# A change to a kernel

A Trainium2 kernel in Tile. Each change is traced through the code before it is run; then its result is given, and at the end why.

## The inputs

From the reference program:

~~~python
D_MODEL = 1024
BATCH = 1
SEQ = 1024
DEPTH = 1
CONV_CH = D_MODEL
CONV_WIDTH = 31
N_HEADS = 16
HEAD_DIM = 64
ATTN_DIM = N_HEADS * HEAD_DIM
DILATION_GROUPS = ((128, 1), (512, 4), (2048, 16))
ATTN_BLOCK = 128
D_FF = 2816
FFN_CONV_WIDTH = 3
EPS = 1e-6
SPLITS = (2 * CONV_CH, 2 * CONV_CH + ATTN_DIM, 2 * CONV_CH + 2 * ATTN_DIM, 2 * CONV_CH + 3 * ATTN_DIM)
IN_COLS = 2 * CONV_CH + 3 * ATTN_DIM + 2 * D_MODEL
kernel_name = "hybrid_conformer_conv_dilated_attn_block"
_drawn_inputs = setup_inputs
def setup_inputs(seed: int = 0) -> dict:
    key = jax.random.key(seed)
    ks = jax.random.split(key, 18)
    f32 = jnp.float32
    def nrm(k, shape, scale):
        return jax.random.normal(k, shape, f32) * scale
    return {
        'x': nrm(ks[0], (BATCH, SEQ, D_MODEL), 1.0),
        'norm1_g': 1.0 + nrm(ks[1], (DEPTH, D_MODEL), 0.1),
        'w_in': nrm(ks[2], (DEPTH, D_MODEL, IN_COLS), D_MODEL ** -0.5),
        'gate_b': nrm(ks[3], (DEPTH, 2 * D_MODEL), 0.02),
        'conv_w': nrm(ks[4], (DEPTH, CONV_WIDTH, CONV_CH), CONV_WIDTH ** -0.5),
        'conv_b': nrm(ks[5], (DEPTH, CONV_CH), 0.02),
        'conv_norm_g': 1.0 + nrm(ks[6], (DEPTH, CONV_CH), 0.1),
        'w_conv_out': nrm(ks[7], (DEPTH, CONV_CH, D_MODEL), CONV_CH ** -0.5),
        'q_norm_g': 1.0 + nrm(ks[8], (DEPTH, HEAD_DIM), 0.1),
        'k_norm_g': 1.0 + nrm(ks[9], (DEPTH, HEAD_DIM), 0.1),
        'w_attn_out': nrm(ks[10], (DEPTH, ATTN_DIM, D_MODEL), ATTN_DIM ** -0.5),
        'w_out': nrm(ks[11], (DEPTH, D_MODEL, D_MODEL), D_MODEL ** -0.5),
        'norm2_g': 1.0 + nrm(ks[12], (DEPTH, D_MODEL), 0.1),
        'w_up': nrm(ks[13], (DEPTH, D_MODEL, 2 * D_FF), D_MODEL ** -0.5),
        'ffn_conv_w': nrm(ks[14], (DEPTH, FFN_CONV_WIDTH, 2 * D_FF), FFN_CONV_WIDTH ** -0.5),
        'ffn_conv_b': nrm(ks[15], (DEPTH, 2 * D_FF), 0.02),
        'w_down': nrm(ks[16], (DEPTH, D_FF, D_MODEL), D_FF ** -0.5),
    }
def setup_inputs(seed=0):
    import zlib
    import numpy as np
    out = dict(_drawn_inputs(seed))
    spreads = {}
    factors = {'gate_b': 8.0, 'conv_b': 4.126, 'q_norm_g': 4.121, 'k_norm_g': 3.58, 'ffn_conv_b': 4.043}
    for name, (base, spread) in spreads.items():
        noise = np.random.default_rng([zlib.crc32(name.encode()), seed]).standard_normal(out[name].shape)
        drawn = base * np.exp(spread * noise) if base else spread * noise
        out[name] = __import__('jax').numpy.asarray(drawn.astype(out[name].dtype))
    for name, factor in factors.items():
        out[name] = (out[name] * factor).astype(out[name].dtype)
    return out
~~~

## The kernel

This version passes the check below. Parts that the changes do not touch are left out, as marked.

~~~python
# ... lines 1 to 4 stand in the diff
import concourse.bass as bass
import concourse.bacc as bacc
import concourse.tile as tile
from concourse import mybir
from concourse.bass_utils import run_bass_kernel_spmd
from concourse.masks import make_identity
from concourse._compat import with_exitstack
F32 = mybir.dt.float32
F32R = mybir.dt.float32r
AF = mybir.ActivationFunctionType
ALU = mybir.AluOpType
# ... lines 16 to 18 left out
P = 128
D = 1024
T = 1024
KT = D // P
H = 16
DH = 64
DFF = 2816
FT = DFF // P
CW = 31
# ... lines 28 to 30 left out
WARM = 7
FRONT = (0, 1, 0, 0, 0, 0, 1, 1)
BEHIND = (0, 1, 0, 2, 2, 0, 1, 1)
BACK = 12
READ = 5
DEEP = 2
NEAR_END = 4
VALUES = 6
COPIES = (-1, 0, 1)
APART = (2, 3, 4, 5, 6)
# ... lines 41 to 47 stand in the diff
C_CW = 0
C_CB = C_CW + KT * CW
C_CG = C_CB + KT
C_GB = C_CG + KT
C_FW = C_GB + 2 * KT
C_FB = C_FW + 2 * FT * FW
C_QG = C_FB + 2 * FT
C_KG = C_QG + 1
C_N = C_KG + 1
@with_exitstack
def block_kernel(ctx: ExitStack, tc: tile.TileContext, x, xT, x0, g2, pack, mask,
                 w_first, w_ch, w_qkv, w_co, w_ao, w_o, w_up, w_down, out):
    nc = tc.nc
    act, dve, pool, pe, sp = nc.scalar, nc.vector, nc.gpsimd, nc.tensor, nc.sync
    cst = ctx.enter_context(tc.tile_pool(name="cst", bufs=1))
    wp = ctx.enter_context(tc.tile_pool(name="wp", bufs=1))
    psB = ctx.enter_context(tc.tile_pool(name="psB", bufs=4, space=PSUM))
    pairs_cm = tc.tile_pool(name="psA", bufs=2, space=PSUM)
    psA = [pairs_cm.__enter__()]
    dr = ctx.enter_context(tc.tile_pool(name="dr", bufs=1, space=DRAM))
    def big_ps(name):
        return psA[0].tile([P, T], F32, tag="A", name=name)
    def bank_ps(name):
        return psB.tile([P, 512], F32, tag="B", name=name)
    pk = cst.tile([P, C_N], F32, name="pk")
# ... lines 73 to 77 left out
    def split(hi, lo, src):
        act.activation(hi, src, AF.Copy)
        dve.tensor_tensor(out=lo, in0=src, in1=hi.bitcast(F32), op=ALU.subtract)
    def stage(src, name):
        raw = wp.tile([P, 1024], F32, tag="raw", bufs=4, name=f"raw_{name}")
        sp.dma_start(raw.rearrange("p (a b) -> p a b", a=src.shape[1]) if len(src.shape) == 3 else raw, src)
# ... lines 84 to 89 left out
    def wpiece(src, name, raw=None):
        raw = stage(src, name) if raw is None else raw
# ... lines 92 to 99 left out
    def gemm_half(o, w, actT, half):
        hi, lo = w
        ah, al = actT[0][half], actT[1][half]
        for k in range(KT):
# ... lines 104 to 106 left out
            yield
# ... lines 108 to 128 left out
    def spill(dst, src):
        sp.dma_start(dst.bitcast(F32), src.bitcast(F32))
    def fetch(dst, src):
        sp.dma_start(dst.bitcast(F32), src.bitcast(F32))
    dq, dk = ([dr.tile([P, 2, 4, T], F32R, name=f"{n}{i}") for i in range(2)] for n in ("dq", "dk"))
    dv = [dr.tile([T, 8, P], F32R, name=f"dv{i}") for i in range(2)]
    db12 = [dr.tile([P, 4, 512], F32R, name=f"db12_{i}") for i in range(2)]
    dgate = [dr.tile([P, T], F32, name=f"dgate{i}") for i in range(16)]
    da = dr.tile([P, KT, T], F32, name="da")
    dya = [dr.tile([P, T], F32, name=f"dya{i}") for i in range(8)]
    do_ = dr.tile([KT, 2, P, T], F32, name="do")
    dff = [dr.tile([P, T], F32, name=f"dff{i}") for i in range(FT)]
# ... lines 141 to 145 left out
    count = [0, 0, 0]
    marks = [0, 0]
    def ask_piece(hi, lo, src):
        pieces.append((hi, lo, src, count[2]))
        count[0] += 1
    half_done, highs = [], []
    def piece_low():
        while half_done:
            hi, lo, src = half_done.pop(0)
            dve.tensor_tensor(out=lo, in0=src, in1=hi.bitcast(F32), op=ALU.subtract)
            count[1] += 1
    def piece_high(age=0):
        if pieces and count[2] - pieces[0][3] >= age:
            hi, lo, src, _ = pieces.popleft()
            highs.append(act.activation(hi, src, AF.Copy))
            half_done.append((hi, lo, src))
# ... lines 162 to 165 left out
    def side_steps(hT, da, firsts, seconds):
# ... lines 167 to 175 left out
        def ask_conv(half, k):
# ... lines 177 to 179 left out
            marks[half] = count[0]
        def gate(c, half):
            def go(w):
# ... lines 183 to 189 left out
                steps = gemm_half(gp, w, hT, half)
                for _ in range(KT - 1):
                    yield next(steps)
                next(steps)
                sg = cst.tile([P, 512], F32, tag="f2", bufs=2, name=f"gs_{c}_{half}")
                act.activation(sg, gp, AF.Copy)
                sp.dma_start(dgate[c][:, half * 512 : half * 512 + 512], sg)
                yield
            uses.append((w_ch[16 + c], f"gt{c}", go))
        def conv_out(c, half):
            def go(w):
# ... lines 201 to 203 left out
                steps = gemm_half(yp, w, aT, half)
                for _ in range(KT - 1):
                    yield next(steps)
                next(steps)
                ya = cst.tile([P, 512], F32, tag="f2", bufs=2, name=f"ya_{c}_{half}")
                act.activation(ya, yp, AF.Copy)
                sp.dma_start(dya[c][:, half * 512 : half * 512 + 512], ya)
                yield
            uses.append((w_co[c], f"co{c}", go))
# ... lines 213 to 224 left out
        src = {n: w for w, n, _ in uses}
        last = {n: i for i, (_, n, _) in enumerate(uses)}
        got = {}
        for i, (_, n, go) in enumerate(uses):
            while len(got) < min(len(keys), keys.index(n) + 3):
# ... lines 230 to 233 left out
                got[keys[k]] = w, count[0]
# ... lines 235 to 237 left out
            while count[1] < need:
                one_piece()
            yield from go(w)
    def load_split(dst, src, half, name, ks=range(0, KT, 2)):
# ... lines 242 to 247 left out
    hb1_cm = tc.tile_pool(name="hb1", bufs=1, side="right", reuse_waits="tile")
# ... lines 249 to 253 left out
    pT_cm = tc.tile_pool(name="phT", bufs=1, side="right", reuse_waits="tile")
    pT = pT_cm.__enter__()
    p1_cm = tc.tile_pool(name="ph1", bufs=1)
    p1 = p1_cm.__enter__()
    if True:
# ... lines 259 to 265 left out
        xt_ = [[rooms4[i - 2] if i > 1 and not half else
                p1.tile([P, CW - 1 + T], F32, tag="apad", bufs=9, name=f"xT{half}_{i}") for i in range(4)]
               for half in range(2)]
        xts = [[t[:, 0 if i or half else KT :][:, 0:T].rearrange("p (a b) -> p a b", a=2) for i, t in enumerate(ts)]
# ... lines 270 to 273 left out
        raw0 = [wp.tile([P, 1024], F32, tag="raw", bufs=4, name=f"raw_gv{n}") for n in range(4)]
        def first_weights(k):
            for i, c in enumerate(sides(k)):
                sp.dma_start(of_piece(raw0, k)[:, c],
                             w_first[k].rearrange("p c -> (p c)").rearrange("(i p c) -> i p c", i=len(sides(k)), p=P)[i])
        for k in range(KT):
            if k:
                sp.dma_start(xk(0, k), xT[0, k])
            else:
                sp.dma_start(xt_[0][0][:, 0 : KT + 512], x0)
            first_weights(k)
        xn = [None] * 8
        def natural(tt):
            xn[tt] = rooms[tt - 2] if tt > 1 else p1.tile([P, CW - 1 + T], F32, tag="apad", bufs=9, name=f"xn_{tt}")[:, 0:T]
            return sp.dma_start(xn[tt], x[tt * P : (tt + 1) * P, :])
        for tt in range(4, 8):
            natural(tt)
        for i in range(4):
            sp.dma_start(xts[1][i], xT[1, 2 * i : 2 * i + 2].rearrange("k p t -> p k t"))
        for tt in range(2):
# ... lines 294 to 299 left out
        st1 = p1.tile([P, 2, 8], F32, name="st1")
        fr = p1.tile([P, 8], F32R, name="fr")
        ones_r = p1.tile([P, P], F32R, name="ones_r")
        def squares(tt):
            act.activation(xn[tt], xn[tt], AF.Square, accum_out=st1[:, 0, tt : tt + 1])
# ... lines 305 to 313 left out
        def diagonals(half):
            c = slice(4 * half, 4 * half + 4)
            dgs[half] = [p1.tile([P, 527], F32R, tag="csum", bufs=1, name=f"dg_{half}")[:, 0:512],
                         p1.tile([P, T], F32R, tag="sqacc", bufs=1, name=f"dgl_{half}")[:, 0:512]]
# ... lines 318 to 325 left out
        def high(half, k, scale=None):
            kw = {} if scale is None else {"scale": scale}
            act.activation(hT[0][half][:, k, :], xk(half, k), AF.Copy, **kw)
# ... lines 329 to 343 left out
        def first_split(k):
            raw, hi, lo = (of_piece(t, k) for t in (raw0, *wfirst))
            for c in sides(k):
                act.activation(hi[:, c], raw[:, c], AF.Copy)
# ... lines 348 to 356 left out
        apad = []
        turns = lambda t: t.rearrange("p (m s) -> p s m", s=2)
        apad_room = []
        def padded(c):
            a = p1.tile([P, CW - 1 + T], F32, tag="apad", bufs=9, name=f"apad_{c}")
            apad_room.append(a)
            apad.append(a.rearrange("p (s m) -> p s m", s=2))
            pool.memset(apad[c][:, :, 0:15], 0.0)
        def gated(c, half, raw):
            if half == 0:
                padded(c)
            a = apad[c][:, :, 15 + half * 256 : 15 + half * 256 + 256]
# ... lines 369 to 378 left out
        def banks(c, half, big):
# ... lines 380 to 382 left out
            else:
                glu0[c, half] = [bank_ps(f"glu{n}_{c}_{half}") for n in "gv"]
# ... lines 385 to 387 left out
        with tc.manual_schedule(engines={ENG.Activation, ENG.DVE, ENG.PE}):
# ... lines 389 to 391 left out
            act.activation(bias2, ones[:, 0:KT], AF.Copy)
            act.activation(ones_r, ones, AF.Copy)
# ... lines 394 to 399 left out
            for tt in range(4, 8):
                squares(tt)
# ... lines 402 to 412 left out
            with tc.issue_after(last_x.ins):
                sp.dma_start(pk, pack)
# ... lines 415 to 417 left out
            for k in range(KT):
                high(1, k)
                if 1 < k < 6:
                    squares(k - 2)
# ... lines 422 to 432 left out
            rows[0] = p1.tile([P, T], F32, tag="sqacc", bufs=1, name="rb")[:, 0:512]
            act.activation(rows[0], spread0, AF.Copy)
            pair(1, 1, b, HH + HL + LH, 0)
            glu0[1, 1].append(bank_ps("gluv_1_1"))
# ... lines 437 to 441 left out
            for k in range(KT):
# ... lines 443 to 448 left out
                elif k == 2:
                    w2.append(wpiece(w_ch[2], "v2", raw2[1]))
                elif k == 4:
                    gated(1, 1, False)
        behind_norm = ctx.enter_context(ExitStack())
        behind_norm.enter_context(tc.issue_after(settled1.ins))
        dve.tensor_tensor(out=qkg, in0=pk[:, C_QG : C_QG + 1], in1=pk[:, C_KG : C_KG + 1], op=ALU.mult)
        dve.tensor_scalar(qkg, qkg, DH ** -0.5, None, op0=ALU.mult)
        behind_norm.close()
        for i in range(2):
            spill(db12[i], hT[i][1][:, 0:4, :])
        sqacc = p1.tile([P, T], F32, tag="sqacc", bufs=1, name="sqacc")
        taps = pk[:, C_CW : C_CW + KT * CW].rearrange("p (c j) -> p c j", c=KT)
        both = p1.tile([P, KT, 16], F32, name="both")
# ... lines 463 to 491 stand in the diff
                dve.tensor_tensor(out=acc[:, 512:], in0=s_, in1=acc[:, 0:512], op=ALU.subtract)
                yield
# ... lines 494 to 559 stand in the diff
            for _ in range(n):
                pulled[0] += next(steps, 7) != 7
            if n==400: print("PULLED", pulled, file=sys.stderr)
            if n==400: pulled[0]=-9999
        def conv_factors():
            pss = conv_banks[2]
            for tt in range(8):
                pe.matmul(pss[:, tt : tt + 1], sqacc[:, tt * P : (tt + 1) * P], ones[:, 0:1], start=True, stop=True)
            rs8 = p1.tile([P, 8], F32, name="crs8")
            cs8 = p1.tile([P, 8], F32, name="css8")
            rstd_of(rs8, pss[:, 0:8], D, cs8)
            return rs8
        def conv_diagonal(rs8):
            room = pq[:, 0:T]
# ... lines 574 to 576 left out
            conv_acc.append(room)
        def conv_spread():
            dgs = conv_acc[8].rearrange("p (a b) -> p a b", a=8)
            for tt in range(8):
# ... lines 581 to 583 left out
                if tt % 4 == 3:
                    dve.tensor_copy(sqacc[:, (tt // 4) * 512 : (tt // 4) * 512 + 512], psr)
        def conv_result(c):
            ct = conv_acc[c]
            dve.tensor_tensor(out=ct, in0=ct, in1=sqacc, op=ALU.mult)
            ordered = conv_acc[c - 1]
            act.activation(turns(ordered), ct.rearrange("p (s m) -> p s m", s=2), AF.Silu,
                           scale=pk[:, C_CG + c : C_CG + c + 1])
# ... lines 592 to 595 left out
        sub, add = ALU.subtract, ALU.add
# ... lines 597 to 616 left out
            s = raws[n][2] = wp.tile([P, 1024], F32, tag="raw", bufs=4, name=f"gs_{n}")
# ... lines 618 to 629 left out
        def begun(n):
            c11[n] = cst.tile([P, 512], F32, tag="f2", bufs=2, name=f"c11_{n}")
            act.activation(c11[n], xz[n][:, 0:512], AF.Copy)
            tt_(c11[n], xz[n][:, 512:1024], c11[n], add)
            if n < len(GLU):
                act.activation(c11[n], c11[n], AF.Sigmoid)
            else:
                sp.dma_start(dgate[PAIRS[n][0] - 16][:, 0:512], c11[n])
        half_of = lambda c, half: apad[c][:, :, 15 + half * 256 : 15 + half * 256 + 256]
# ... lines 639 to 641 left out
        with tc.issue_after(settled1.ins), tc.manual_schedule(engines=hand):
            padded(2)
            gv = [big_ps(f"glu{n}_2") for n in "gv"]
# ... lines 645 to 667 left out
            pq = p1.tile([P, CW - 1 + T], F32, tag="apad", bufs=9, name="pq")
# ... lines 669 to 674 left out
            for n, (a, b) in enumerate(PAIRS):
                X = xz[n][:, 0:512]
                Y = spare_bank
                (sh, sl), (gh, gl) = pw[n]["s12"], pw[n]["s3"]
                inner = 0 < n < N - 1
                glu = n < len(GLU)
                if n + 2 < N:
                    load(n + 2, 0)
                if n + 1 < N:
                    load(n + 1, 1)
                parts(n, "s4", "s4")
                if n == 0:
                    begun(1)
                    for i in range(2):
                        tt_(xts[1][2 + i], xts[0][2 + i], xts[1][2 + i], sub)
                if inner:
# ... lines 691 to 706 stand in the diff
                    sp.dma_start(dgate[b - 16][:, 512:1024], p5)
                if n + 1 < N:
                    sums(n + 1)
# ... lines 710 to 725 stand in the diff
                else:
                    c21 = cst.tile([P, 512], F32, tag="f2", bufs=2, name=f"c21_{n}")
                    act.activation(c21, X, AF.Copy)
                    sp.dma_start(dgate[b - 16][:, 0:512], c21)
                if inner:
# ... lines 731 to 737 stand in the diff
                    def last_v1(c=b):
                        act.activation(c12, c12, AF.Sigmoid)
                        dve.tensor_tensor(out=half_of(c, 1), in0=turns(p5), in1=turns(c12), op=ALU.mult)
                else:
                    sp.dma_start(dgate[a - 16][:, 512:1024], c12)
        for i in range(2):
            fetch(b12[i], db12[i])
        pT_cm.__exit__(None, None, None)
        def qkv_head(ch, tt, ps):
            kind, g8 = ch % 3, ch // 3
            psv = ps.rearrange("p (h d) -> p h d", h=8)
            if kind == 2:
                vt = p1a.tile([P, 1024], F32R, tag="t4", bufs=4, name=f"v_{ch}_{tt}").rearrange("p (h s d) -> p h s d", h=8, s=2)
                split(vt[:, :, 0, :], vt[:, :, 1, :], psv)
                spill(dv[g8][tt * P : (tt + 1) * P], vt.rearrange("p h s d -> p h (s d)"))
                return None
            sq = p1a.tile([P, 512], F32, tag="sq", bufs=2, name=f"sq_{ch}_{tt}")
            ss = p1a.tile([P, 8], F32, tag="ss8", bufs=2, name=f"ss8_{ch}_{tt}")
            rs = p1a.tile([P, 8], F32, tag="rs8", bufs=2, name=f"rs8_{ch}_{tt}")
            act.activation(sq, ps, AF.Square)
            dve.tensor_reduce(out=ss, in_=sq.rearrange("p (h d) -> p h d", h=8), axis=AX.X, op=ALU.add)
            rstd_of(rs, ss, DH, ss)
            qn = p1a.tile([P, 512], F32, tag="qn", bufs=3, name=f"qn_{ch}_{tt}")
            for h in range(8):
                act.activation(qn[:, h * DH : h * DH + DH], psv[:, h, :], AF.Copy, scale=rs[:, h : h + 1])
            return ch, tt, qn
        def qkv_tail(ch, tt, qn):
            kind, g8 = ch % 3, ch // 3
            pt = turn_banks[tt % 2]
            for j in range(4):
                pe.transpose(pt[:, j * P : (j + 1) * P], qn[:, j * P : (j + 1) * P], ident)
            qh = p1a.tile([P, 512], F32R, tag="qh", bufs=2, name=f"qh_{ch}_{tt}")
            ql = p1a.tile([P, 512], F32R, tag="ql", bufs=2, name=f"ql_{ch}_{tt}")
            if kind == 0:
                act.activation(qh, pt, AF.Copy, scale=qkg)
                dve.scalar_tensor_tensor(out=ql, in0=pt, scalar=qkg, in1=qh.bitcast(F32),
                                         op0=ALU.mult, op1=ALU.subtract)
            else:
                split(qh, ql, pt)
            dst = dq if kind == 0 else dk
            for s, t in ((0, qh), (1, ql)):
                spill(dst[g8][:, s, :, tt * P : (tt + 1) * P], t.rearrange("p (a b) -> p a b", a=4))
# ... lines 780 to 787 stand in the diff
        slots = [[wp.tile([P, 1024], F32R, tag=f"w{a}", bufs=4, name=f"qkv_{a}{i}") for a in ("hi", "lo")]
                 for i in range(4)]
        slots.append([p1a.tile([P, 1024], F32R, name=f"qkv_{a}4") for a in ("hi", "lo")])
        def qkv_piece(ch, j):
            piece = slots[(4 * ch + j) % 5]
            split(*piece, wqkv[ch][j])
            return [t.rearrange("p (a b) -> p a b", a=2) for t in piece]
        last = 48
        banks_, sums_, norms_ = {}, {}, {}
        wnow = []
        def head_sums(n):
            ch, tt = divmod(n, 8)
            ps = banks_[n]
            if ch % 3 == 2:
                psv = ps.rearrange("p (h d) -> p h d", h=8)
                vt = p1a.tile([P, 1024], F32R, tag="t4", bufs=4, name=f"v_{ch}_{tt}").rearrange("p (h s d) -> p h s d", h=8, s=2)
                split(vt[:, :, 0, :], vt[:, :, 1, :], psv)
                spill(dv[ch // 3][tt * P : (tt + 1) * P], vt.rearrange("p h s d -> p h (s d)"))
                return
            sq = p1a.tile([P, 512], F32, tag="sq", bufs=2, name=f"sq_{ch}_{tt}")
            ss = p1a.tile([P, 8], F32, tag="ss8", bufs=2, name=f"ss8_{ch}_{tt}")
            rs = p1a.tile([P, 8], F32, tag="rs8", bufs=2, name=f"rs8_{ch}_{tt}")
            act.activation(sq, ps, AF.Square)
            dve.tensor_reduce(out=ss, in_=sq.rearrange("p (h d) -> p h d", h=8), axis=AX.X, op=ALU.add)
            rstd_of(rs, ss, DH, ss)
            sums_[n] = rs
        def head_norm(n):
            if n not in sums_:
                return
            psv = banks_[n].rearrange("p (h d) -> p h d", h=8)
            qn = norms_[n] = p1a.tile([P, 512], F32, tag="qn", bufs=3, name=f"qn_{n}")
            for h in range(8):
                act.activation(qn[:, h * DH : h * DH + DH], psv[:, h, :], AF.Copy, scale=sums_[n][:, h : h + 1])
        def head_turn(n):
            if n not in norms_:
# ... lines 823 to 828 stand in the diff
                ch, tt = divmod(n, 8)
                kind, g8 = ch % 3, ch // 3
                if tt == 0 and n:
                    wnow = wnext
# ... lines 833 to 842 stand in the diff
                    rs8 = conv_factors()
                if n == TAIL_AT + 3:
                    conv_diagonal(rs8)
                if n == TAIL_AT + 4:
                    conv_spread()
                head_sums(n)
                for c in range(*RESULTS.get(n, (0, 0))):
                    conv_result(c)
                head_turn(n - 2)
# ... lines 852 to 874 stand in the diff
    p2b_cm = tc.tile_pool(name="ph2b", bufs=1, side="right", reuse_waits="tile")
    p2b = p2b_cm.__enter__()
    if True:
        gates = side_steps(hT, da, (), LATE)
        vals = {}
        laid = {}
        def ready2(tag, shape, dt, bufs, name):
            return laid.pop(tag) if tag in laid else p2b.tile(shape, dt, tag=tag, bufs=bufs, name=name)
        def values(h):
            v = p2b.tile([P, 8, P], F32R, tag="v", bufs=2, name=f"v_{h}")
            fetch(v, dv[h // 8].rearrange("(t p) h d -> p h t d", p=P)[:, h % 8])
            vf = p2b.tile([P, 4, P], F32R, tag="vf", bufs=2, name=f"vf_{h}")
            fetch(vf, dv[h // 8][0:512].rearrange("(j r) h d -> j h r d", r=4)[:, h % 8])
# ... lines 888 to 893 left out
        def by_residue(h, n):
            t = tiles[h][0][:, 512:] if n == 0 else tiles[h][n][:, 0:512]
# ... lines 896 to 900 left out
        def least(pt, s, m, nm):
            dve.tensor_tensor_reduce(out=pt, in0=s, in1=m, scale=-1.0, scalar=3e38,
                                     op0=ALU.add, op1=ALU.min, accum_out=nm)
        def score_bank(at, name):
            return (psH.tile([P, 512], F32, tag="S", name=name) if at % 2 else
                    psH.tile([P, T], F32, tag="A", name=name)[:, 0:512])
        def score(h, tiles, units):
            q, kh, kl, m = tiles
            made = []
            if units == ("far",):
                return score_far(h, m)
            s = score_bank(at_[0], f"s_{h}_{units[0]}")
            tag, size = "p" + "".join(map(str, units)), sum((i + 1 - lowest(i)) * P for i in units)
            whole = ready2(tag, [P, size], F32, 2, f"{tag}_{h}")
            at = 0
            for i in units:
# ... lines 917 to 921 left out
                pts[h, i] = whole[:, c], st
                made.append((s[:, c], m[:, 512 - c.stop + c.start : 512], *pts[h, i]))
            for sc, mc, pt, st in made:
                least(pt, sc, mc, st[:, 0:1])
            return [u[2:] for u in made]
        def score_far(h, m):
            s = psH.tile([P, T], F32, tag="A", name=f"s_{h}_far").rearrange("p (r a j) -> p r a j", r=4, a=2)
            whole = ready2("pf", [P, 512], F32, 2, f"pf_{h}").rearrange("p (r j) -> p r j", r=4)
# ... lines 930 to 932 left out
            dve.tensor_tensor(out=whole, in0=s[:, :, 1], in1=m[:, 512:640].unsqueeze(1).to_broadcast([P, 4, P]), op=ALU.add)
            for r in range(4):
                pts[h, "far", r] = whole[:, r], own[h][:, 1, r]
                least(whole[:, r], s[:, r, 0], whole[:, r], own[h][:, 1, r, 0:1])
            return [pts[h, "far", r] for r in range(4)]
        def powers(pt, st):
            act.activation(pt, pt, AF.Exp, bias=st[:, 0:1], scale=-1.0, accum_out=st[:, 1:2])
# ... lines 940 to 948 left out
        def near_to_far(h):
            for i in range(4):
                queued[:] = [sp.dma_start(other[h][32 * i : 32 * i + 32, 1], own[h][:, 0, i])]
        def far_out(h):
            sp.dma_start(dstat[h % 2], own[h][:, 1])
        def far_to_near(h):
            with tc.issue_after(queued[0].ins):
                sp.dma_start(other[h][:, 0], dstat[h % 2].rearrange("(i a) r s -> (a r) i s", i=4))
        def compare(h):
            f = ready2("both", [P, 2, 4], F32, 2, f"both_{h}")
# ... lines 959 to 972 left out
        def flip(h, half, group):
# ... lines 974 to 979 left out
            if group == ("far",):
                for r in range(4):
                    turn(r, pts[h, "far", r][0])
                    uses.append((("far", r), slice(r * P, (r + 1) * P)))
                c = slice(0, 512)
            else:
                used = []
                for kt in group:
# ... lines 988 to 993 left out
                    uses.append(((kt, slice((q0 - 4 * half) * P, (q1 - 4 * half) * P)), cols))
                    used.append(cols)
# ... lines 996 to 998 left out
            act.activation(runs(ph[:, c]), order(pp[:, c]), AF.Copy)
# ... lines 1000 to 1017 left out
        def result(h, half):
# ... lines 1019 to 1021 left out
            read_out[h, half] = act.activation(tmp.rearrange("p (i a r) -> p i a r", i=4, r=4),
                                               o.rearrange("p (i r a) -> p i a r", i=4, r=4), AF.Copy)
            sp.dma_start(do_[h // 2].rearrange("i (d r) t -> (i d) r t", r=2)[:, h % 2, cs], tmp)
        def fill(n):
            for _ in range(n):
                next(gates, None)
        hb2, o_sums, o_highs, settled_o = [], [], [], []
        def o_fetch(half, k):
            cs = slice(half * 512, half * 512 + 512)
            part = lambda i: do_[k : k + 2, i, :, cs].rearrange("k p t -> p k t")
            raw = stage(part(0), f"o_{half}{k}").rearrange("p (a b) -> p a b", a=2)
            hi, lo = (oT[i][half][:, k : k + 2, :] for i in range(2))
            fetch(lo, part(1))
            return raw, hi, lo
        def o_step(new):
            if o_highs:
                raw, hi, lo = o_highs.pop()
                settled_o.append(dve.tensor_tensor(out=lo, in0=raw, in1=hi.bitcast(F32), op=ALU.subtract))
            if o_sums:
                raw, hi, lo = o_sums.pop()
                act.activation(hi, raw, AF.Copy)
                o_highs.append((raw, hi, lo))
            if new:
                raw, hi, lo = new.pop(0)
                dve.tensor_tensor(out=raw, in0=raw, in1=lo.bitcast(F32), op=ALU.add)
                o_sums.append((raw, hi, lo))
        SCORES = (((3,), (2,), (1,), (0,)), (("far",), (7,), (6,), (4, 5)))
        slots = [(h, half, n) for h in range(H) for half in range(2) for n in range(4)]
        pts = {}
        late, done = [], None
        for tag, n, dt, bufs in (("pf", 512, F32, 2), ("p7", 512, F32, 2), ("p6", 384, F32, 2), ("p45", 512, F32, 2),
                                 ("p3", 512, F32, 2), ("p2", 384, F32, 2), ("p1", 256, F32, 2), ("p0", 128, F32, 2),
# ... lines 1054 to 1056 left out
        with tc.manual_schedule(engines={ENG.Activation, ENG.DVE, ENG.PE, ENG.Pool}):
# ... lines 1058 to 1060 left out
            for at in range(len(slots) + BACK + 1):
                count[2] += 1
                cur = slots[at] if at < len(slots) else None
                front, behind = (FRONT[at % 8], BEHIND[at % 8] + (START[at] if at < BACK else 0)) if cur else TAIL
                new = []
                if cur is not None:
# ... lines 1067 to 1090 left out
                while len(pend) > (DEEP if at < len(slots) + NEAR_END else 1):
                    for w in pend.pop(0):
                        done = weigh(*w) or done
                late = []
                if done is not None:
                    result(*done)
                    done = None
# ... lines 1098 to 1107 left out
                if at == len(slots):
                    p2_cm.__exit__(None, None, None)
                    hb2.append(ctx.enter_context(tc.tile_pool(name="hb2a", bufs=1, reuse_waits="tile")))
# ... lines 1111 to 1128 left out
    psA[0] = ctx.enter_context(tc.tile_pool(name="psA2", bufs=2, space=PSUM, reuse_waits="tile"))
    hb2.append(ctx.enter_context(tc.tile_pool(name="hb2b", bufs=1, reuse_waits="tile")))
    def hb2_tile(shape, dt, tag, name):
        return hb2[int(tag[3])].tile(shape, dt, tag=tag, name=name)
    p3_cm = tc.tile_pool(name="ph3", bufs=1, reuse_waits="tile")
    p3 = p3_cm.__enter__()
    if True:
# ... lines 1136 to 1145 left out
        sp.dma_start(gb2, bass.AP(tensor=g2.tensor, offset=g2.offset, ap=[[0, P], [1, D]]))
# ... lines 1147 to 1257 left out
        for tt in range(8):
# ... lines 1259 to 1267 left out
        for tt in range(4):
# ... lines 1269 to 1287 left out
            s = wp.tile([P, 1024], F32, tag="raw", bufs=4, name=f"s12_{f}")
# ... lines 1289 to 1310 left out
        sub, add = ALU.subtract, ALU.add
# ... lines 1312 to 1316 left out
        with tc.manual_schedule(engines={ENG.Activation, ENG.DVE, ENG.PE}):
# ... lines 1318 to 1343 left out
            t1 = [view(wp.tile([P, 1024], F32, tag="raw", bufs=4, name=f"cb_t1_{i}")) for i in range(2)]
            xc = wp.tile([P, 1024], F32, tag="raw", bufs=4, name="xc")
            hb1_cm.__exit__(None, None, None)
            p4r_cm = tc.tile_pool(name="ph4r", bufs=1, side="right", reuse_waits="tile")
# ... lines 1348 to 1369 left out
            p4_cm = tc.tile_pool(name="ph4", bufs=1, reuse_waits="tile")
# ... lines 1371 to 1394 left out
            X, Z = xz0[:, 0:512], xz0[:, 512:1024]
# ... lines 1396 to 1418 left out
    if True:
        def up_end(f, u):
            for part in range(2):
                src, acc = u[:, part], u[:, 2 + part]
# ... lines 1423 to 1432 left out
        def up_rest(f, xz, sw, gw, s4):
# ... lines 1434 to 1436 left out
            X, Z = xz if f == 2 else (xz[:, 0:512], xz[:, 512:1024])
# ... lines 1438 to 1451 left out
            whole = product(X, gh[:, 4:8], gl[:, 4:8], *blk["t4"], False)
# ... lines 1453 to 1458 left out
            raw = pl.tile([P, G * 512], F32, tag="raw" if pl is wp else "wr", bufs=4,
                          name=f"wr{k}{j}_{fs[0]}")[:, : len(fs) * 512]
# ... lines 1461 to 1464 left out
        for f in range(FT):
# ... lines 1466 to 1477 left out
            with tc.issue_after(settled.ins), tc.issue_after(formed.ins):
                if f:
                    copied, whole, last_u = up_rest(f, *r)
# ... lines 1481 to 1489 left out
    with tc.tile_pool(name="ph5", bufs=1, reuse_waits="tile") as p5_:
        keep3 = {}
        xs_ = [big_ps(f"dx_{n}") for n in range(2)]
        X = [t[:, h * 512 : h * 512 + 512] for t in xs_ for h in range(2)]
# ... lines 1494 to 1514 left out
        sub, add = ALU.subtract, ALU.add
        tt = lambda o, a, b, op: dve.tensor_tensor(out=o, in0=a, in1=b, op=op)
# ... lines 1517 to 1554 left out
        def part(n, fs):
# ... lines 1556 to 1585 left out
        def finish(name, banks, half, j, n):
            k = keep3[name][n]
            whole = tt(k, banks[n], k, add)
# ... lines 1589 to 1591 left out
        for fs in groups:
# ... lines 1593 to 1598 left out
            p2 = (gsplit(b21, f"b21_{fs[0]}"), wsplit(a12, f"a12_{fs[0]}"))
# ... lines 1600 to 1684 left out
~~~

## The check

Each version is built for the chip and then run in the instruction-level simulator with its race detector on. The run must end, and the outputs must be finite and agree with the reference within bounds. A version can fail by a data race, a semaphore race, a deadlock, NaN or inf, wrong values, a read of memory that it has not written, or a refusal by the build. The simulator fills memory that was never written with NaN and refuses most reads of bytes that still belong to an earlier tile. Tile gives a tile its slot at its first write; tiles of one tag take their slots in the order in which the code first writes them, while other ready work may be reordered; a deadlock over slots is found when the kernel is built. The race detector takes semaphore waits and drains, with what follows from them, as order. Queue order serves between TensorE's matmuls and transposes, except in the row-tile case below; on another engine it does not order a compute instruction's write after an earlier compute instruction's read, whatever the distance. It also counts as data races, when nothing orders them, two engines on one PSUM bank and 32-partition quadrant, reads included; two matmuls from different row tiles of one tiling mode into one bank and quadrant; and two Pool instructions in which different Q7 cores both read or both write the same 16 partitions, the cores being counted from each operand's start partition. A wait on an engine's compute instruction covers its earlier compute instructions. Most reads of SBUF or PSUM bytes last written under another tensor's name are refused, padding included.

## Change 1, to the kernel above

~~~diff
--- before.py
+++ after.py
@@ -1,4 +1,3 @@
-import itertools
 from collections import deque
 from contextlib import ExitStack
 import numpy as np
@@ -41,7 +40,11 @@
 START = (1, 1, 1, 1, 0, 0, 0, 0, 0, 0, 0, 0)
 TAIL = (1, 1)
 LATE = (12, 13, 14, 15)
-CONV_Q, CONV_V, CONV_7, CONV_0, TAIL_AT = 4, 6, 0, 2, 36
+PULLS = (2, 2, 2, 2)
+ODD_PAIR = 2
+ODDS = (3, 2, 3, 2, 3, 2, 2, 1)
+CONVS = ((3, 5, 5, 5, 5, 4, 5, 1), (2, 7, 7, 7, 7, 6, 7, 4))
+TAIL_AT, HEAD_AT = 36, 44
 RESULTS = {41: (0, 2), 42: (2, 4), 43: (4, 6), 44: (6, 8)}
 GLU = (3, 4, 5, 6, 7)
 PAIRS = tuple((8 + c, c) for c in GLU) + tuple((16 + i, 17 + i) for i in range(0, 12, 2))
@@ -463,29 +466,34 @@
         conv_acc = []
         conv_banks = [bank_ps(f"conv{i}") for i in range(3)]
         spare_bank = bank_ps("spare")
+        odd_sums = {}
+        def odd_steps():
+            for c in range(8):
+                zo = apad[c][:, 1]
+                o = odd_sums[c] = p1.tile([P, 513], F32, tag="codd", bufs=2, name=f"codd_{c}")
+                act.activation(o, zo[:, 0:513], AF.Copy, scale=taps[:, c, 1:2])
+                for i in range(1, 15):
+                    part = p1.tile([P, 513], F32, tag="cpart", bufs=3, name=f"cpart_{c}_{i}")
+                    act.activation(part, zo[:, i : i + 513], AF.Copy, scale=taps[:, c, 2 * i + 1 : 2 * i + 2])
+                    pool.tensor_tensor(out=o, in0=o, in1=part, op=ALU.add)
+                    yield c, i
         def conv_steps():
             dve.tensor_copy(both[:, :, 0:1], taps[:, :, 0:1])
             dve.tensor_tensor(out=both[:, :, 1:16], in0=taps[:, :, 2:31:2], in1=taps[:, :, 1:30:2], op=ALU.add)
             dve.tensor_scalar(bias2, pk[:, C_CB : C_CB + KT], 2.0, None, op0=ALU.mult)
             made = {}
             def begin(c):
-                ze, zo = apad[c][:, 0], apad[c][:, 1]
                 e = conv_banks[2 * c % 3]
-                o = p1.tile([P, 513], F32, tag="codd", bufs=2, name=f"codd_{c}")
-                act.activation(o, zo[:, 0:513], AF.Copy, scale=taps[:, c, 1:2])
-                act.activation(e, ze[:, 0:512], AF.Identity, bias=pk[:, C_CB + c : C_CB + c + 1],
+                act.activation(e, apad[c][:, 0, 0:512], AF.Identity, bias=pk[:, C_CB + c : C_CB + c + 1],
                                scale=taps[:, c, 0:1])
-                made[c] = [e, o, None]
-            def tap(c, out_, src, i, w):
+                made[c] = [e]
+            def tap(out_, src, i, w):
                 dve.scalar_tensor_tensor(out=out_, in0=src[:, i : i + 512], scalar=w, in1=out_, op0=ALU.mult, op1=ALU.add)
-            def odd(c, i):
-                o, zo = made[c][1], apad[c][:, 1]
-                part = p1.tile([P, 513], F32, tag="cpart", bufs=3, name=f"cpart_{c}_{i}")
-                act.activation(part, zo[:, i : i + 513], AF.Copy, scale=taps[:, c, 2 * i + 1 : 2 * i + 2])
-                pool.tensor_tensor(out=o, in0=o, in1=part, op=ALU.add)
             def join(c):
-                e, o, _, s_ = made[c]
-                acc = apad_room[c][:, 0:T]
+                (e, s_), acc = made[c], apad_room[c][:, 0:T]
+                while odd_at[0] < (c, 14):
+                    odd(1)
+                o = odd_sums[c]
                 dve.tensor_tensor(out=acc[:, 0:512], in0=e, in1=o[:, 0:512], op=ALU.add)
                 yield
                 pool.tensor_tensor(out=o[:, 0:512], in0=o[:, 0:512], in1=o[:, 1:513], op=ALU.subtract)
@@ -494,66 +502,55 @@
                 pool.tensor_tensor(out=acc[:, 512:], in0=acc[:, 512:], in1=o[:, 0:512], op=ALU.add)
                 conv_acc.append(acc)
             def squares(c):
-                acc, o = conv_acc[c], made[c][1]
+                acc, o = conv_acc[c], odd_sums[c]
+                squared[0] = c
                 if c == 0:
                     act.activation(sqacc, acc, AF.Square)
                 else:
                     act.activation(o[:, 0:512], acc[:, 0:512], AF.Square)
                     part = p1.tile([P, 513], F32, tag="cpart", bufs=3, name=f"csq_{c}")[:, 0:512]
                     act.activation(part, acc[:, 512:], AF.Square)
-                    made[c].append(part)
-            def add_squares(c):
-                if c:
-                    pool.tensor_tensor(out=sqacc[:, 0:512], in0=sqacc[:, 0:512], in1=made[c][1][:, 0:512], op=ALU.add)
-                    pool.tensor_tensor(out=sqacc[:, 512:], in0=sqacc[:, 512:], in1=made[c][-1], op=ALU.add)
+                    pool.tensor_tensor(out=sqacc[:, 0:512], in0=sqacc[:, 0:512], in1=o[:, 0:512], op=ALU.add)
+                    pool.tensor_tensor(out=sqacc[:, 512:], in0=sqacc[:, 512:], in1=part, op=ALU.add)
             begin(0)
-            for c in range(9):
-                if c == 8:
-                    yield from join(7)
-                    squares(7)
-                    add_squares(7)
-                    return
-                e, o, _ = made[c]
-                ze = apad[c][:, 0]
+            for c in range(8):
+                e, ze = made[c][0], apad[c][:, 0]
                 z = p1.tile([P, 527], F32, tag="csum", bufs=1, name=f"csum_{c}")
                 pool.tensor_tensor(out=z, in0=ze, in1=apad[c][:, 1], op=ALU.add)
-                done = itertools.count()
-                odds = iter(range(1, 15))
-                def step():
-                    if next(done) % 2 == 0:
-                        for n in itertools.islice(odds, 1):
-                            odd(c, n)
-                even = lambda i: tap(c, e, ze, i, taps[:, c, 2 * i : 2 * i + 1])
-                for i in range(1, 4):
+                even = lambda i: tap(e, ze, i, taps[:, c, 2 * i : 2 * i + 1])
+                whole = lambda i: tap(s_, z, i, both[:, c, i : i + 1])
+                for i in range(1, 5):
                     even(i)
-                    step()
                     yield
                 if c:
                     yield from join(c - 1)
+                for i in range(5, 9):
+                    even(i)
+                    yield
                 s_ = conv_banks[(2 * c + 1) % 3]
                 made[c].append(s_)
                 act.activation(s_, z[:, 0:512], AF.Identity, bias=bias2[:, c : c + 1], scale=both[:, c, 0:1])
-                for i in range(4, 16):
+                for i in range(9, 16):
                     even(i)
-                    step()
                     yield
-                    if i > 4:
-                        tap(c, s_, z, i - 4, both[:, c, i - 4 : i - 3])
-                        step()
+                    if i > 9:
+                        whole(i - 9)
                         yield
-                    if i == 7 and c:
+                    if i == 11 and c:
                         squares(c - 1)
-                    if i == 9 and c:
-                        add_squares(c - 1)
-                        del made[c - 1]
-                for i in range(12, 16):
-                    tap(c, s_, z, i, both[:, c, i : i + 1])
-                    step()
-                    if i == 12 and c < 7:
+                for i in range(7, 16):
+                    whole(i)
+                    if i == 11 and c < 7:
                         begin(c + 1)
                     yield
-                assert next(odds, None) is None
-        steps = conv_steps()
+            yield from join(7)
+            squares(7)
+        steps, odds, odd_at, squared = conv_steps(), odd_steps(), [(-1, 14)], [-1]
+        def odd(n):
+            for _ in range(n):
+                c, i = odd_at[0]
+                if i < 14 or c - 1 < squared[0]:
+                    odd_at[0] = next(odds, (9, 0))
         pulled = [0]
         def conv(n):
             import sys
@@ -691,16 +688,16 @@
                     parts(n + 1, 0, "v")
                 if 0 < n <= len(GLU):
                     last_v1()
-                conv(n > len(GLU))
                 product(X, sh[:, 4:8], sl[:, 4:8], *form["t2"], False)
                 act.activation(c12, X, AF.Copy)
                 if n == 0:
                     for i in range(2):
                         token_form("t4", i)
-                conv(3 if n else 0)
+                conv(PULLS[0] if n else 0)
                 product(Y, sh[:, 0:4], sl[:, 0:4], *form["t1"], True)
                 act.activation(p5, Y, AF.Copy)
-                conv(3 if n else 0)
+                odd(1)
+                conv(PULLS[1] if n else 0)
                 product(X, gh[:, 0:4], gl[:, 0:4], *b12, False)
                 tt_(p5, X, p5, add)
                 if not glu:
@@ -710,16 +707,16 @@
                 if inner:
                     pair_first(n + 1)
                     parts(n + 1, 2, "s12")
-                    conv(3)
+                    conv(PULLS[2])
                     begun(n + 1)
-                    conv(2)
+                    odd(1)
+                    conv(PULLS[3])
                 else:
                     product(Y, *pw[n]["s4"], *b22, False)
                     tt_(c12, Y, c12, add)
                     if n + 1 < N:
                         parts(n + 1, 2, "s12")
                 paired = product(X, gh[:, 4:8], gl[:, 4:8], *form["t4"], False)
-                conv(not glu)
                 if glu:
                     padded(b)
                     dve.tensor_tensor(out=half_of(b, 0), in0=turns(X), in1=turns(c11[n]), op=ALU.mult)
@@ -731,7 +728,7 @@
                     product(Y, *pw[n]["s4"], *b22, False)
                 if n + 1 < N:
                     parts(n + 1, 1, "s3")
-                conv(1)
+                odd(ODD_PAIR)
                 if inner:
                     tt_(c12, Y, c12, add)
                 if glu:
@@ -780,8 +777,8 @@
         pairs_cm.__exit__(None, None, None)
         psQ_cm = tc.tile_pool(name="psQ", bufs=1, space=PSUM, reuse_waits="tile")
         psQ = psQ_cm.__enter__()
-        turn_banks = [psQ.tile([P, 512], F32, tag="T", bufs=1, name="qt"), spare_bank]
-        psQ.tile([P, 512], F32, tag="Q", bufs=3, name="qkv")
+        turn_banks = [psQ.tile([P, 512], F32, name="qt"), spare_bank]
+        qkv_banks = [psQ.tile([P, 512], F32, name=f"qkv{i}") for i in range(3)]
         p1a_cm = tc.tile_pool(name="ph1a", bufs=1, side="right", reuse_waits="tile")
         p1a = p1a_cm.__enter__()
         wqkv = [[stage(w_qkv[0, :, 2 * j : 2 * j + 2, :], f"qkv0_{j}") for j in range(4)]]
@@ -823,6 +820,17 @@
                 return
             (ch, tt), qn = divmod(n, 8), norms_[n]
             qkv_tail(ch, tt, qn)
+        queued = []
+        def head(h):
+            hp, r, g8 = h // 2, (h % 2) * DH, h // 8
+            q = p2.tile([P, T], F32R, tag="q", bufs=2, name=f"q_{h}")
+            kk = p2.tile([P, 2, T], F32R, tag="kk", bufs=2, name=f"kk_{h}")
+            m = p2.tile([P, 640], F32, tag="m", bufs=2, name=f"m_{h}")
+            fetch(q, dq[g8].rearrange("p s c t -> (p s) c t")[2 * r : 2 * r + P, hp % 4, :])
+            for s in range(2):
+                fetch(kk[s:P:2], dk[g8][r : r + DH, :, hp % 4, :])
+            queued[:] = [sp.dma_start(m, mask[h])]
+            return q, kk[:, 0], kk[:, 1], m
         with tc.manual_schedule(engines=hand):
             wnow = [qkv_piece(0, j) for j in range(4)]
             for n in range(last):
@@ -833,10 +841,11 @@
                 if tt == 2 and ch < 5:
                     k2, g2_ = (ch + 1) % 3, (ch + 1) // 3
                     wqkv.append([stage(w_qkv[k2 * 2 + g2_, :, 2 * j : 2 * j + 2, :], f"qkv{ch + 1}_{j}") for j in range(4)])
-                banks_[n] = psQ.tile([P, 512], F32, tag="Q", bufs=3, name=f"qkv_{ch}_{tt}")
+                banks_[n] = qkv_banks[(n + 1) % 3]
                 last_v = gemm_tok(banks_[n], hT, wnow, tt)
-                import sys; (n == TAIL_AT and print('BEFORE TAIL', pulled, file=sys.stderr))
-                conv(400 if n == TAIL_AT else CONV_7 if tt == 7 else CONV_0 if tt == 0 else CONV_V if kind == 2 else CONV_Q)
+                import sys; (n <= TAIL_AT and print('TAIL', n, pulled, odd_at, file=sys.stderr))
+                odd(ODDS[tt])
+                conv(400 if n == TAIL_AT else CONVS[kind == 2][tt])
                 if tt == 7 and ch < 5:
                     wnext += [qkv_piece(ch + 1, j) for j in range(1, 4)]
                 if n == TAIL_AT + 2:
@@ -852,23 +861,13 @@
                 head_norm(n - 1)
                 if tt == 5 and ch < 5:
                     wnext = [qkv_piece(ch + 1, 0)]
-        queued = []
-        def head(h):
-            hp, r, g8 = h // 2, (h % 2) * DH, h // 8
-            q = p2.tile([P, T], F32R, tag="q", bufs=2, name=f"q_{h}")
-            kk = p2.tile([P, 2, T], F32R, tag="kk", bufs=2, name=f"kk_{h}")
-            m = p2.tile([P, 640], F32, tag="m", bufs=2, name=f"m_{h}")
-            fetch(q, dq[g8].rearrange("p s c t -> (p s) c t")[2 * r : 2 * r + P, hp % 4, :])
-            for s in range(2):
-                fetch(kk[s:P:2], dk[g8][r : r + DH, :, hp % 4, :])
-            queued[:] = [sp.dma_start(m, mask[h])]
-            return q, kk[:, 0], kk[:, 1], m
+                if n == HEAD_AT:
+                    p1_cm.__exit__(None, None, None)
+                    p2_cm = tc.tile_pool(name="ph2", bufs=1, reuse_waits="tile")
+                    p2 = p2_cm.__enter__()
+                    tiles = {0: head(0)}
         act.activation(warm, mhalf[:, 0:7], AF.Exp)
         p1a_cm.__exit__(None, None, None)
-        p1_cm.__exit__(None, None, None)
-        p2_cm = tc.tile_pool(name="ph2", bufs=1, reuse_waits="tile")
-        p2 = p2_cm.__enter__()
-        tiles = {0: head(0)}
     psQ_cm.__exit__(None, None, None)
     psH_cm = tc.tile_pool(name="psH", bufs=1, space=PSUM, reuse_waits="tile")
     psH = psH_cm.__enter__()
~~~

### Trace

**Step 1. The hunks.**
- Imports: `itertools` is dropped.
- Constants: `PULLS`, `ODD_PAIR`, `ODDS`, `CONVS` and `HEAD_AT` replace the four `CONV_*` constants.
- Conv generator: the odd taps move to `odd_steps`. Tags `codd` (2 slots), `cpart` (3) and `csum` (1) and the three `conv_banks` are touched. `join` and `squares` change, and the squares' Pool adds follow at once.
- Pair loop: new pull counts, and `odd` calls from n=0.
- PSUM `psQ`: fixed tiles `qt`, `qkv0..2` replace tags T and Q.
- QKV loop: `banks_[n] = qkv_banks[(n + 1) % 3]`.
- `head` is defined earlier; ph1 closes, ph2 opens and `head(0)` runs at n=44 while ph1a is still open.

**Step 2. Are the names bound at call time?** `join` calls `odd`, and `squares` sets `squared[0]`; both are assigned in the enclosing function right after `conv_steps`, before any `next`. `made[c]` starts as `[e]` and gets `s_` appended, so `(e, s_), acc = made[c], ...` unpacks two. The `even` and `whole` lambdas run only within their own trip. `p2` is a cell filled just before `head(0)`. No printed line still uses `itertools`; left-out lines cannot be inspected for it.

**Step 3. Can `while odd_at[0] < (c, 14): odd(1)` spin for ever?** Start: `odd_at=(-1,14)`, `squared=-1`. The guard at i=14 is `c - 1 < squared[0]`: -2 < -1, so channel 0 opens. At (0,14), -1 < -1 is false, so channel 1 waits for `squares(0)`, emitted in trip 1 at `if i == 11 and c`. `join(1)` comes in trip 2, when squared=0 and -1 < 0 holds. In general `join(c)` needs squared ≥ c-1, and `squares(c-1)` stands in trip c, before trip c+1. The last is `join(7)`, after trip 7 set squared to 6: at (6,14), 5 < 6 opens channel 7. Once exhausted, `next(odds, (9, 0))` compares above (7,14). The loop always ends.

**Step 4. Slots of `codd` and `cpart`.** Channel c+1 opens only after `squares(c)` has been emitted, so `codd_{c-1}`, whose slot it takes, has its last accessors (the square's Pool add) already in the code. Every `cpart` is written on ACT and consumed by the next Pool add; `csq_c` likewise, since its Pool add now follows immediately. Each slot wait points to an earlier instruction. Whether Pool belongs to `hand` is left out, but program order has no cycle.

**Step 5. Tap coverage.** Evens: 1–4, 5–8, 9–15, with tap 0 in `begin`. Sums: `whole(i-9)` for i=10..15 gives 1–6, then `range(7,16)` gives 7–15, with tap 0 in the Identity. Odds: scale tap 1 first, then 2i+1 for 1..14, up to tap 29. That matches 16 even and 15 odd taps, as before.

**Step 6. Conv banks.** e(c) is bank 2c%3, s(c) is (2c+1)%3. Trip 1: e=2, s=0; bank 0 was e(0), read by `join(0)`, which is exhausted before `s_` is seeded. `begin(2)` writes bank 1 = s(0), also read by `join(0)`. Trip 7: e(7)=2, s(7)=0, against e(6)=0 and s(6)=1. The whole of `join(6)` precedes. Each overwrite follows its readers in code on the same named tile, so Tile's recorded dependencies order it.

**Step 7. Are the inputs of the odd taps ready at n=0?** The first `odd(1)` reads `apad[0][:, 1]`, columns i..i+513, at most 527. The room is 2×527: columns 0:15 come from `pool.memset`, 15:527 from the two halves. The gating body of channel 0 is partly left out; the printed `gated(1, 1, False)` lies in the preceding block. Later channels: the pair loop advances conv by 8 steps for n=1..9 and 4 at n=10, 76 in all. Trip 0 takes 4+4+13+9=30 and later trips a few more for `join`, so it ends in trip 2. Channels 3..7 are padded at n=0..4. No missing index or unwritten room appears.

**Step 8. Overwriting `apad[c]` with `acc`.** `join(c)` writes `apad_room[c][:, 0:T]`. The new hazard would be an odd tap of c after that. The `while` finishes (c,14) first, so all ACT reads are earlier accesses of that tile and the write waits on them.

**Step 9. The drain at n=36.** The loop yields 164 steps over n=0..35 (33+33+47+33+18), plus 76. The rest falls under `conv(400)`. It then runs `join(7)` and `squares(7)`, so `sqacc` is complete before `conv_factors` at n=38 and `conv_banks[2]` is no longer needed.

**Step 10. QKV banks.** Capacity: psB holds 4 banks, psQ 1+3. Do untagged tiles made in a comprehension share one slot? `slots.append([p1a.tile(... name=...) for a in ("hi", "lo")])` in a `bufs=1` pool needs two distinct live tiles, so distinct names give distinct slots. Bank use: n=0 takes 1, n=1 takes 2, n=2 takes 0, n=3 takes 1 again; `head_norm(0)` was emitted at n=1, before that gemm. At n=47 bank 0 was last read by n=44's `head_sums`. Accesses by PE and ACT or DVE to one bank are on one tile and get serialized.

**Step 11. Closing ph1 at n=44.** Order at n=44: `head_sums(44)`, `conv_result(6)`, `conv_result(7)`, `head_turn(42)`, `head_norm(43)`, then the exit. Later ph1 accesses? n=45..47 is ch 5, kind 2: `head_sums` uses p1a's `t4`; 43..45 have no entry in `norms_`. `conv` and `odd` draw from exhausted generators: n=36 ended channel 7, and (7,14) with squared=7 gives (9,0). `hT` outlives ph1 in any case, since `side_steps(hT, ...)` uses it later. The end of `conv_result` is left out.

**Step 12. `head(0)` data and stacks.** It fetches `dq[0]` and `dk[0]`, spilled by ch 0 and ch 1; the last tail, for n=15, is emitted at n=17. The DRAM reads depend on those spills. The ph2 fetches wait, with `reuse_waits="tile"`, for ph1 users that are all earlier; none depends on a later SP transfer, so a blocked SP queue resolves. ph1a is on the right and ph1 and ph2 on the left; the pT exit inside ph1's life shows that the sides close independently. The printed ph2 tiles are 8+16+5 KiB, while ph1 held at least nine 4216-byte rooms beside ph1a. The full ph2 total is not formable.

**Step 13. Pool partitions and operands.** All Pool operands are SBUF and start at partition 0, so each core keeps its own 16 partitions; the Trainium skill bars Pool from PSUM, and none of the moved Pool ops names a bank. `e` and `s_` are touched by ACT and DVE only.

**Step 14. Weighing.** Every suspicion closes on printed lines. The riskiest new access is `head(0)`'s write into ph1's freed bytes while the QKV loop still runs; it is closed by `for c in range(*RESULTS.get(n, (0, 0)))` ending at (6, 8) for n=44, before the exit. The residue is unseen lines: another `itertools` use, deferred work in `conv_result`, the ph2 total. The forecast is a pass.

Verdict before the run: it passes the check (chance of passing: 85 in 100).

### Result

The version passed the check.

## Why change 1 passed

A near version deadlocked:

~~~text
DeadlockException: Deadlock detected!
Tile csum_3_2639 (needed by I-2640, InstTensorTensor from kernel.py::518) is waiting for a slot of tag 'csum' of pool 'ph1' (bufs=1); all of that tag's slots are held by csum_2_2055.
Tile codd_3_2395 (needed by I-2396, InstActivation from kernel.py::474) is waiting for a slot of tag 'codd' of pool 'ph1' (bufs=2); all of that tag's slots are held by codd_1_1363, codd_2_1906.
Tile raw_qkv2_0_2988 (needed by I-2989, InstDMACopy from kernel.py::86) is waiting for a slot of tag 'raw' of pool 'wp' (bufs=4); all of that tag's slots are held by raw_qkv1_0_2472, raw_qkv1_1_2474, raw_qkv1_2_2476, raw_qkv1_3_2478.
[cut]
~~~

From that version to this one:

~~~diff
--- before.py
+++ after.py
@@ -504,4 +504,5 @@
             def squares(c):
                 acc, o = conv_acc[c], odd_sums[c]
+                squared[0] = c
                 if c == 0:
                     act.activation(sqacc, acc, AF.Square)
@@ -545,8 +546,10 @@
             yield from join(7)
             squares(7)
-        steps, odds, odd_at = conv_steps(), odd_steps(), [(-1, 0)]
+        steps, odds, odd_at, squared = conv_steps(), odd_steps(), [(-1, 14)], [-1]
         def odd(n):
             for _ in range(n):
-                odd_at[0] = next(odds, (9, 0))
+                c, i = odd_at[0]
+                if i < 14 or c - 1 < squared[0]:
+                    odd_at[0] = next(odds, (9, 0))
         pulled = [0]
         def conv(n):
~~~

The easiest place to break is tag `codd`, which has two slots. From channel 1 on, each `codd` tile is last used by its channel's `squares`, which overwrites part of it on ACT and then reads it on Pool; `codd_0` is last read by Pool in `join(0)`. The printed pulls put `odd` ahead of `conv`: the pair loop makes 11+9+22=42 odd pulls, without the guard exactly channels 0 to 2, and 76 conv pulls. Those end 14 steps into trip 2, two pulls before `squares(1)` is emitted.

In the near version `odd` was unguarded. The QKV loop calls `odd(ODDS[tt])`, with 3 at n=0, before `conv`, so the 43rd pull writes `codd_3` ahead of `squares(1)`. The message shows that: `codd_3` waits while `codd_1, codd_2` hold both slots. ACT stuck there likely also strands `csum_2`'s readers and the raw pieces' splits, giving the other waits; the engines in `hand` are left out.

Here `if i < 14 or c - 1 < squared[0]:` opens channel c+1 only once `squares(c)` has been emitted. That is one channel stricter than two slots need. The start value `(-1, 14)` with `[-1]` still admits channel 0. The rule comes from the checker's statement and the message: tiles of one tag take slots in written order, so a first write must not precede the release it needs on its own in-order stream.

On a chip. No chip run of this version is shown, and a pass in the simulator leaves that open.

The trace in hindsight. Steps 3 and 4 decided it: the guard never blocks `join`, and each new `codd` finds its slot's last readers already emitted. Recounts agree: 76 and 164 pulls, leaving 16 of 256 for `conv(400)`. Step 13 has one false phrase: "touched by ACT and DVE only"; `e` of channel 7 is `conv_banks[2]`, which `conv_factors` later writes with `pe.matmul`, as step 9 knew. Step 4's "(the square's Pool add)" is false for `codd_0`: `squares(0)` does not touch it, and its last reader is a Pool add in `join(0)`, which is emitted still earlier, so the conclusion stands. The pass settles the left-out doubts for this check: other `itertools` uses, `conv_result`'s hidden lines, the ph2 space and the untagged `psQ` tiles. Step 4 did not work out how far `odd` would run ahead without the guard. Steps 7, 11 and 12 leaned partly on left-out lines.

To carry over. When a producer of slot-limited tiles is split off to run at its own rate, count its pulls against the consumer's, and check that a guard stops each new tile's first write until the slot's last reader has been emitted.
